# A change to a kernel

A Trainium2 kernel in raw Bass. Each change is traced through the code before it is run; then its result is given, and at the end why.

## The inputs

From the reference program:

~~~python
D_MODEL = 1024
BATCH = 1
SEQ = 256
DEPTH = 1
N_HEADS = 8
HEAD_DIM = 64
ATTN_WIDTH = N_HEADS * HEAD_DIM
CONV_WIDTH = D_MODEL // 2
CONV_KERNEL = 31
MOBA_BLOCK = 256
MOBA_TOPK = 3
Q_CHUNK = 64
D_FF = 4 * D_MODEL
EPS = 1e-6
IN_COLS = 3 * ATTN_WIDTH + 2 * CONV_WIDTH + 2 * D_MODEL
kernel_name = "hybrid_moba_conformer_conv_block"
_drawn_inputs = setup_inputs
def setup_inputs(seed: int = 0) -> dict:
    key = jax.random.key(seed)
    ks = jax.random.split(key, 20)
    n = jax.random.normal
    f = jnp.float32
    return {
        "x": n(ks[0], (BATCH, SEQ, D_MODEL), f),
        "g_mix": 1.0 + 0.02 * n(ks[1], (DEPTH, D_MODEL), f),
        "w_in": n(ks[2], (DEPTH, D_MODEL, IN_COLS), f) * D_MODEL ** -0.5,
        "b_glu": 0.02 * n(ks[3], (DEPTH, 2 * CONV_WIDTH), f),
        "w_dw": n(ks[4], (DEPTH, CONV_KERNEL, CONV_WIDTH), f) * CONV_KERNEL ** -0.5,
        "b_dw": 0.02 * n(ks[5], (DEPTH, CONV_WIDTH), f),
        "ln_g": 1.0 + 0.02 * n(ks[6], (DEPTH, CONV_WIDTH), f),
        "ln_b": 0.02 * n(ks[7], (DEPTH, CONV_WIDTH), f),
        "w_conv_pw": n(ks[8], (DEPTH, CONV_WIDTH, D_MODEL), f) * CONV_WIDTH ** -0.5,
        "b_conv_pw": 0.02 * n(ks[9], (DEPTH, D_MODEL), f),
        "w_attn_up": n(ks[10], (DEPTH, ATTN_WIDTH, D_MODEL), f) * ATTN_WIDTH ** -0.5,
        "w_out": n(ks[11], (DEPTH, D_MODEL, D_MODEL), f) * D_MODEL ** -0.5,
        "g_ffn": 1.0 + 0.02 * n(ks[12], (DEPTH, D_MODEL), f),
        "w_ff1": n(ks[13], (DEPTH, D_MODEL, D_FF), f) * D_MODEL ** -0.5,
        "w_ff2": n(ks[14], (DEPTH, D_FF, D_MODEL), f) * D_FF ** -0.5,
        "g_final": 1.0 + 0.02 * n(ks[15], (D_MODEL,), f),
    }
def setup_inputs(seed=0):
    import zlib
    import numpy as np
    out = dict(_drawn_inputs(seed))
    spreads = {}
    factors = {'g_mix': 6.01,
     'b_glu': 8.0,
     'b_dw': 12.966,
     'ln_g': 26.14,
     'ln_b': 26.5,
     'b_conv_pw': 18.977,
     'g_ffn': 8.832,
     'g_final': 8.102}
    for name, (base, spread) in spreads.items():
        noise = np.random.default_rng([zlib.crc32(name.encode()), seed]).standard_normal(out[name].shape)
        drawn = base * np.exp(spread * noise) if base else spread * noise
        out[name] = __import__('jax').numpy.asarray(drawn.astype(out[name].dtype))
    for name, factor in factors.items():
        out[name] = (out[name] * factor).astype(out[name].dtype)
    return out
~~~

## The kernel

This version passes the check below. Parts that the changes do not touch are left out, as marked.

~~~python
from contextlib import ExitStack
import concourse.bass as bass
from concourse import mybir
P = 128
T = 256
TT = T // P
D = 1024
KD = D // P
HEADS, HD = 8, 64
A = HEADS * HD
C = D // 2
CC = C // P
TAPS = 31
F = 4 * D
W = 512
HK = 4
EPS = 1e-6
SCALE = HD ** -0.5
MASKED = -1e30
SLOTS = 4
WARM = 7
AHEAD = 3
AHEAD_LOOP = 2
OUT_AT = (512, 608)
SCALED = ((0, 0, 512), (1, 0, 288), (1, 288, 608))
ORDER = [3, 4, 0, 1, 2, 5, 6, 7, 8]
UG, Q, K, V, GA, GC = 1, 2, 3, 4, 5, 7
U_ATTN = 2 * len(ORDER)
U_CONV = U_ATTN + 2
U_OUT = U_CONV + 2
U_FF = U_OUT + 4
FB = F // W
U_LOOP = U_FF + 2
U_LAST = U_LOOP + 4 * (FB - 1)
UNITS = U_LAST + 2
assert U_LOOP % SLOTS == 0
S_VEC = 1
GLU_AT = {2: 0, 4: 1}
Q_BANKS = (0, 1, 4, 5)
S_QSCALE, S_KT = 6, 8
S_ATT = 9
PAIRS = HEADS // 2
S_OLO = S_ATT + 6
S_GATE = 14
S_LN = 16
S_SILU = U_ATTN
CONV = [(tap, c) for tap in range(1, 10) for c in (0, 1)]
CONV += [(tap, c) for tap in range(1, 10) for c in (2, 3)]
CONV += [(tap, c) for tap in range(10, TAPS) for c in range(4)]
CONV_AT = {2: 6, 3: 12, 4: 9, 5: 9, 6: 9, 7: 7, 8: 6, 9: 5, 10: 8, 11: 11, 12: 12, 13: 11, 14: 10, 15: 5}
assert len(CONV) == sum(CONV_AT.values()) == (TAPS - 1) * 4
F32 = mybir.dt.float32
F32R = mybir.dt.float32r
BF16 = mybir.dt.bfloat16
ALU = mybir.AluOpType
ACT = mybir.ActivationFunctionType
AX = mybir.AxisListType
V_BGLU, V_BDW, V_LNG, V_LNB, V_GFFN = 0, 8, 12, 16, 20
VROWS = 28
DW_ROWS = 112
def conv_share(step):
    first = sum(CONV_AT[m] for m in CONV_AT if m < step)
    return range(first, first + CONV_AT.get(step, 0))
def conv_before(m):
    tap, c = CONV[m]
    return CONV.index((tap - 1, c)) if tap > 1 else None
def build(nc, x, g_mix, w_in, b_glu, w_dw, b_dw, ln_g, ln_b, w_conv_pw, b_conv_pw,
# ... lines 68 to 89 left out
    def glu_source(n, part):
        b, half = divmod(n, 2)
        col = (ORDER[0] + part) * W + b * W // 2
        return win_v[:, HK * half:HK * half + HK, col:col + W // 2]
    with ExitStack() as ctx:
        def sb(name, shape, dt=F32):
            return ctx.enter_context(nc.sbuf_tensor(name, shape, dt))
        def sem(name):
            return ctx.enter_context(nc.semaphore(name))
# ... lines 99 to 106 left out
        nat = sb("nat", [P, TT, D])
        gates = sb("gates", [P, 2, TT, D])
        v_nat = sb("v_nat", [P, TT, A])
        qk_t = sb("qk_t", [P, 2, CC, T])
        probs = sb("probs", [P, 768])
        probs_t = sb("probs_t", [P, 768])
        o_t = sb("o_t", [P, CC, T])
        PAD = TAPS - 1
# ... lines 115 to 135 left out
        smax = sb("smax", [P, PAIRS, 4])
# ... lines 137 to 141 left out
        vec_rows = o_t[0:VROWS, 0, 0:P]
        dw_rows = o_t[0:TAPS * CC, 1, 0:P]
        bias_bc = gfin_bc
        hid = nat[:, 0, :].rearrange("p (c t) -> p c t", c=4)
        hid_sq = nat[:, 1, :].rearrange("p (c t) -> p c t", c=4)
        silu_x = zn[:, :, :].rearrange("p t c -> p (t c)").rearrange("p (c t) -> p c t", c=CC)
        ps = ctx.enter_context(nc.psum_tensor("ps", [P, 8, W], F32))
        TB, SB0 = 4, 6
        def x_chunk(k):
            bank = (4, 5, 2, 2, 3, 3, 7, 7)[k]
            return ps[:, bank, k % 2 * T:k % 2 * T + T]
        def tile_chunks(bank, t):
            return ps[:, bank + t, :].rearrange("p (c t) -> p c t", c=4)
        def o_pair():
            return ps[:, TB + 1, T:2 * T]
        def chunks(bank):
            return ps[:, bank:bank + 2, :].rearrange("p b n -> p (b n)").rearrange("p (c t) -> p c t", c=4)
        raw_full = [sem(f"raw_full{i}") for i in range(SLOTS)]
# ... lines 160 to 195 left out
        evac = sem("evac")
# ... lines 197 to 220 left out
        exp_made = sem("exp_made")
        p_tr = sem("p_tr")
        pt_made = sem("pt_made")
        pv_done = sem("pv_done")
        rinv_made = sem("rinv_made")
        norm_made = sem("norm_made")
        ot_made = sem("ot_made")
# ... lines 228 to 258 left out
        def raw_count(n):
            return 16 * (n // SLOTS + 2)
        @block.sync
        def _(sp):
            def load(n, source):
                if n >= SLOTS:
                    sp.wait_ge(lo_made, n - SLOTS + 1)
                sp.dma_start(raw[:, n % SLOTS], source).then_inc(raw_full[n % SLOTS], 16)
            def load_halves(n, rows, full):
                for part in range(2):
                    sp.dma_start(raw[:, n, rows, part * W // 2:(part + 1) * W // 2],
                                 glu_source(n, part)[:, rows]).then_inc(full, 16)
# ... lines 271 to 320 left out
            def inverse_root(k, source, count):
                pool.wait_ge(ms_made, count)
                n = source.shape[1]
                nc.gpsimd.tensor_tensor(rstd[:, k, 0:n], source, half_neg[:, 0:n], ALU.pow).then_inc(rstd_made, 1)
# ... lines 325 to 328 left out
        def _(act):
# ... lines 330 to 333 left out
            def high(n):
                act.wait_ge(raw_full[n % SLOTS], raw_count(n))
                if n >= SLOTS:
                    act.wait_ge(used, n - SLOTS + 1)
                part = slice(0, HK) if n > 3 else slice(2, HK)
                nc.scalar.copy(w_hi[:, n % SLOTS, part], raw[:, n % SLOTS, part]).then_inc(hi_made, 1)
            act.wait_ge(zero_made, 1)
            nc.scalar.activation(first_sig[:], zero_b[:, 0:1], ACT.Sigmoid)
            def square_input(t):
                nc.scalar.activation(nat[:, t], res[:, t], ACT.Square, accum_out=sq_sum[:, 0, t:t + 1]).then_inc(sq_made, 1)
            act.wait_ge(gmix_tr, 1)
            nc.scalar.copy(gmix[:], ps[:, SB0, 0:KD]).then_inc(gmix_made, 1)
            act.wait_ge(gmix_made, 1)
            for pair in range(4):
                for k in (2 * pair, 2 * pair + 1):
                    act.wait_ge(x_tr, 1 if k == 0 else pair + 2)
                    nc.scalar.activation(a_hi[:, k], x_chunk(k), ACT.Copy, scale=gmix[:, k:k + 1]).then_inc(xt_hi, 1)
                if pair == 0:
                    act.wait_ge(first_full, 32)
                    nc.scalar.copy(w_hi[:, 0, 1], raw[:, 0, 1]).then_inc(first_hi[1], 1)
                if pair == 1:
                    high(0)
                if pair == 2:
                    act.wait_ge(second_full, 32)
                    nc.scalar.copy(w_hi[:, 1, 0:2], raw[:, 1, 0:2]).then_inc(second_hi, 1)
            high(1)
            act.wait_ge(third_full, 32)
            nc.scalar.copy(w_hi[:, 2, 0:2], raw[:, 2, 0:2]).then_inc(third_hi, 1)
            act.wait_ge(x_full[0], 16)
            square_input(0)
# ... lines 364 to 366 left out
            act.wait_ge(fourth_full, 32)
            nc.scalar.copy(w_hi[:, 3, 0:2], raw[:, 3, 0:2]).then_inc(fourth_hi, 1)
            def queries_out():
                act.wait_ge(used, 2 * Q + 2)
                for half in range(2):
                    bank = Q_BANKS[2 * half]
                    nc.scalar.copy(qk_t[:, 0, 2 * half:2 * half + 2], ps[:, bank:bank + 2, 0:T]).then_inc(q_made, 1)
            def take(b):
                bank = 2 * (b % 2)
                act.wait_ge(used, 2 * b + 2)
                if b == 0:
                    act.wait_ge(rstd_made, 1)
                if b == K:
                    act.wait_ge(glu_tr, CC)
                if b == GA:
                    dst, fn = gates[:, 0, :, 0:W], ACT.Copy
                elif b < 2 or b == K:
                    dst, fn = nat[:, :, (b % 2) * W:(b % 2) * W + W], ACT.Copy
                elif b == V:
                    dst, fn = v_nat[:], ACT.Copy
                else:
                    g, col = divmod(b - GA, 2)
                    dst, fn = gates[:, g, :, col * W:col * W + W], ACT.Sigmoid
                for t in range(TT):
                    last = nc.scalar.activation(dst[:, t], ps[:, bank + t], fn, scale=rstd[:, 0, t:t + 1])
                last.then_inc(evac, 1)
            def keys_out():
                act.wait_ge(k_tr, 1)
                nc.scalar.copy(qk_t[:, 1], chunks(SB0)).then_inc(k_made, 1)
            def exps(p):
                act.wait_ge(nbias_made, p + 1)
                for h in range(2):
                    nc.scalar.activation(probs[:, 256 * h:256 * h + 256], ps[:, SB0 + h, 0:256], ACT.Exp,
                                         bias=nbias[:, p, h:h + 1], scale=q_scale[:, 1:2], accum_out=psums[:, p, h:h + 1])
                for h in range(2):
                    last = nc.scalar.activation(probs[:, 512 + 128 * h:640 + 128 * h], ps[:, SB0 + h, 256:384],
                                                ACT.Exp, bias=nbias[:, p, 2 + h:3 + h], scale=q_scale[:, 0:1],
                                                accum_out=psums[:, p, 2 + h:3 + h])
                last.then_inc(exp_made, 1)
            def normalise(p):
                act.wait_ge(rinv_made, p + 1)
                act.wait_ge(exp_made, p + 1)
                for h in range(2):
                    part = probs[:, 256 * h:256 * h + 256]
                    nc.scalar.activation(part, part, ACT.Copy, scale=rinv[:, p, h:h + 1])
                for h in range(2):
                    part = probs[:, 512 + 128 * h:640 + 128 * h]
                    last = nc.scalar.activation(part, part, ACT.Copy, scale=rinv[:, p, 2 + h:3 + h])
                last.then_inc(norm_made, 1)
            def o_out(p):
                act.wait_ge(pv_done, p + 1)
                nc.scalar.copy(o_t[:, p], o_pair()).then_inc(ot_made, 1)
            def probs_out(p):
                act.wait_ge(p_tr, p + 1)
                if p:
                    act.wait_ge(pv_done, p)
                nc.scalar.copy(probs_t[:], ps[:, TB:TB + 2, :].rearrange("p b n -> p (b n)")[:, 0:768]).then_inc(pt_made, 1)
            def set_bias(col):
                act.wait_ge(bias_full, 16)
                for t in range(TT):
                    act.wait_ge(m_attn, 2 * col + t + 1)
                    nc.scalar.copy(ps[:, 2 * (1 - col) + t], bias_bc[:, col * W:col * W + W]).then_inc(bias_set, 1)
            for n in range(U_LOOP):
                if n == U_ATTN + 1:
                    set_bias(0)
                if n == S_VEC:
                    take(0)
                    act.wait_ge(vec_tr, 1)
                    nc.scalar.copy(vec[:], ps[:, SB0, P:P + VROWS]).then_inc(vec_made, 1)
                    act.wait_ge(dw_tr, 1)
                    nc.scalar.copy(dw[:], ps[:, SB0 + 1, P:P + TAPS * CC]).then_inc(vec_made, 1)
                    high(AHEAD)
                if n and n + AHEAD < U_LOOP + AHEAD_LOOP and n not in GLU_AT:
# ... lines 440 to 456 left out
                    keys_out()
                if n == 2 * Q + 1:
                    queries_out()
                elif n < U_ATTN and n % 2 == 1 and 0 < n // 2 < GA:
                    take(n // 2)
                if S_ATT + 2 <= n < S_ATT + 2 + PAIRS:
                    o_out(n - S_ATT - 2)
                if S_ATT + 1 <= n <= S_ATT + PAIRS:
                    probs_out(n - S_ATT - 1)
                if S_ATT <= n < S_ATT + PAIRS:
                    exps(n - S_ATT)
                    normalise(n - S_ATT)
                if n == S_ATT + PAIRS - 1:
                    take(GA)
                if n < U_ATTN and n % 2 == 1 and n // 2 > GA:
                    take(n // 2)
                if n == S_GATE:
                    act.wait_ge(evac, GA)
                    part = gates[:, 0, :, 0:W]
                    nc.scalar.activation(part, part, ACT.Sigmoid).then_inc(gate_made, 1)
                if n == S_OLO:
                    act.wait_ge(ot_made, PAIRS)
                    nc.scalar.copy(b_hi[:, 0:CC], o_t[:]).then_inc(o_hi, 1)
                if n == S_SILU:
                    for c in range(CC):
# ... lines 482 to 484 left out
                    for half in range(2):
                        act.wait_ge(silu_made, half + 1)
                        pair = slice(2 * half, 2 * half + 2)
                        nc.scalar.copy(b_hi[:, CC + 2 * half:CC + 2 * half + 2], silu_x[:, pair]).then_inc(cz_hi, 1)
                if n in (U_CONV + 1, U_OUT):
                    col, bank = n - U_CONV - 1, (TB, SB0)[n - U_CONV - 1]
                    for t in range(TT):
                        act.wait_ge(m_tr, 2 * col + t + 1)
                        nc.scalar.copy(a_hi[:, 4 * col:4 * col + 4, t * P:t * P + P], tile_chunks(bank, t)).then_inc(m_hi, 1)
                if n in (U_OUT + 3, U_FF):
                    half = 0 if n == U_OUT + 3 else 1
# ... lines 496 to 504 left out
            def cross_out(blocks, units):
                for half in range(2):
                    if half == 0:
                        act.wait_ge(ff1_half, blocks)
                    else:
                        act.wait_ge(used, units)
                    nc.scalar.copy(hid[:, 2 * half:2 * half + 2],
                                   ps[:, TB + 2 * half:TB + 2 * half + 2, T:2 * T]).then_inc(cross_made, 1)
            def hidden_high(dst, blocks):
                act.wait_ge(square_made, blocks)
                nc.scalar.copy(dst[:, 0:4], hid_sq).then_inc(f_hi, 1)
            act.wait_ge(sq_made, 2 * TT)
            act.wait_ge(ms_made, 3)
# ... lines 518 to 523 left out
            with act.Fori(0, FB - 1) as i:
                for j in range(4):
                    slot = (j + AHEAD_LOOP) % SLOTS
                    act.wait_ge(raw_full[slot], i * 16 + raw_count(U_LOOP + j + AHEAD_LOOP))
                    act.wait_ge(used, i * 4 + (U_LOOP + j + AHEAD_LOOP - SLOTS + 1))
                    nc.scalar.copy(w_hi[:, slot], raw[:, slot]).then_inc(hi_made, 1)
                    if j == 0:
                        act.wait_ge(used, i * 4 + U_LOOP)
# ... lines 532 to 540 left out
            def square_sum(count, t, part, sums):
                act.wait_ge(ff_done, count)
                nc.scalar.activation(nat[:, t, part], sums, ACT.Square, scale=rsq[:, t:t + 1],
                                     accum_out=sq_sum[:, 2, count - 1:count]).then_inc(sq_made, 1)
            def last_root():
                act.wait_ge(sq_made, 2 * TT + 5)
                act.wait_ge(mean_part, 3)
                nc.scalar.activation(root[:], sq_sum[:, 2, 4:5], ACT.Sqrt, bias=sq_sum[:, 1, 3:4],
                                     scale=1.0 / D).then_inc(root_made, 1)
            def scaled_out(t, at):
                act.wait_ge(rstd_made, 3 + t)
                act.wait_ge(y_scaled, 2 + 3 * t)
                nc.scalar.activation(res[:, t, at:D], gates[:, 0, t, at:D], ACT.Copy,
                                     scale=rstd[:, 3 + t, 0:1]).then_inc(out_made_act, 1)
                act.wait_ge(out_made_act, t + 1)
                act.dma_start(out_v[:, t, at:D], res[:, t, at:D]).then_inc(stored, 16)
# ... lines 557 to 566 left out
        def _(dve):
            def low(n):
                dve.wait_ge(hi_made, n + 1)
                nc.vector.tensor_tensor(w_lo[:, n % SLOTS], raw[:, n % SLOTS], w_hi[:, n % SLOTS].bitcast(F32),
                                        ALU.subtract).then_inc(lo_made, 1)
            nc.vector.memset(zero_b[:], 0.0).then_inc(zero_made, 1)
            def low_pair(n, pair, made):
                part = slice(2 * pair, 2 * pair + 2)
                nc.vector.tensor_tensor(w_lo[:, n, part], raw[:, n, part], w_hi[:, n, part].bitcast(F32),
                                        ALU.subtract).then_inc(made, 1)
# ... lines 577 to 581 left out
            for pair in range(4):
                for k in (2 * pair, 2 * pair + 1):
                    dve.wait_ge(xt_hi, k + 1 if pair == 0 else 2 * pair + 2)
                    nc.vector.scalar_tensor_tensor(out=a_lo[:, k], in0=x_chunk(k), scalar=gmix[:, k:k + 1],
                                                   in1=a_hi[:, k].bitcast(F32), op0=ALU.mult,
# ... lines 587 to 611 left out
            def conv_products(step):
                for m in conv_share(step):
                    tap, c = CONV[m]
                    if tap == 1:
                        dve.wait_ge(conv_first, c + 1)
                    else:
                        dve.wait_ge(conv_step, conv_before(m) + 1)
                    w = tap * CC + c
                    nc.vector.scalar_tensor_tensor(out=conv[:, c], in0=z[:, c, tap:tap + T], scalar=dw[:, w:w + 1],
                                                   in1=conv[:, c], op0=ALU.mult, op1=ALU.add).then_inc(conv_step, 1)
            def row_max(p):
                dve.wait_ge(scored, p + 1)
                dve.wait_ge(mask_made, 1)
                diagonals = ps[:, SB0:SB0 + 2, P:3 * P]
                nc.vector.tensor_tensor(diagonals, diagonals, mask[:].rearrange("p (h s) k -> p h (s k)", h=1).to_broadcast([P, 2, 2 * P]),
                                        ALU.add).then_inc(masked, 1)
                dve.wait_ge(masked, p + 1)
                nc.vector.tensor_reduce(smax[:, p, 0:2], ps[:, SB0:SB0 + 2, 0:256], AX.X,
                                        ALU.max).then_inc(max_made, 1)
                nc.vector.tensor_reduce(smax[:, p, 2:4], ps[:, SB0:SB0 + 2, 256:384], AX.X,
                                        ALU.max).then_inc(max_made, 1)
                dve.wait_ge(max_made, 2 * p + 2)
                nc.vector.tensor_tensor(nbias[:, p], smax[:, p], q_neg[:], ALU.mult).then_inc(nbias_made, 1)
            def inverse(p):
                dve.wait_ge(exp_made, p + 1)
                nc.vector.reciprocal(rinv[:, p], psums[:, p]).then_inc(rinv_made, 1)
            def tile_products(n, t):
                if t == 0:
                    dve.wait_ge(tile_done, n - U_CONV + 1)
                else:
                    dve.wait_ge(used, n + 1)
            for n in range(U_LOOP):
                if n in GLU_AT:
                    dve.wait_ge(vec_made, 2)
                    for c in (2 * GLU_AT[n], 2 * GLU_AT[n] + 1):
                        dve.wait_ge(glu_sig, c + 1)
                        nc.vector.scalar_tensor_tensor(out=z[:, c, PAD:PAD + T], in0=ps[:, TB + c, 0:T],
                                                       scalar=vec[:, V_BGLU + c:V_BGLU + c + 1], in1=conv[:, c],
                                                       op0=ALU.add, op1=ALU.mult).then_inc(z_made, 1)
                    dve.wait_ge(z_made, 2 * GLU_AT[n] + 2)
                    dve.wait_ge(const_made, 4)
                if n == S_QSCALE:
                    dve.wait_ge(rstd_made, 1)
                    nc.vector.tensor_scalar(q_scale[:], rstd[:, 0, 0:TT], SCALE, None, ALU.mult).then_inc(q_scaled, 1)
                    for at, t in ((0, 1), (2, 0)):
                        nc.vector.tensor_scalar(q_neg[:, at:at + 2], rstd[:, 0, t:t + 1].to_broadcast([P, 2]), -SCALE, None,
                                                ALU.mult).then_inc(q_scaled, 1)
                if n == S_ATT:
                    dve.wait_ge(q_scaled, 3)
                if S_ATT <= n < S_ATT + PAIRS:
                    row_max(n - S_ATT)
                if n == S_LN:
                    dve.wait_ge(conv_tr, 1)
                    for t in range(TT):
                        nc.vector.bn_stats(stats[:, t], ps[:, TB + t]).then_inc(ln_chain, 1)
                    dve.wait_ge(ln_chain, TT)
                    for t in range(TT):
                        last = nc.vector.bn_aggr(mean_var[:, t], stats[:, t])
                    last.then_inc(zn_made, 1)
                    dve.wait_ge(zn_made, 1)
                    nc.vector.tensor_scalar(ln_var[:], mean_var[:, :, 1], EPS, None, ALU.add).then_inc(ms_made, 1)
                    dve.wait_ge(rstd_made, 2)
                    for t in range(TT):
# ... lines 675 to 692 left out
                if n in (U_ATTN, U_ATTN + 1):
                    col = n - U_ATTN
                    dve.wait_ge(used, n + 1)
                    dve.wait_ge(evac, len(ORDER) - 1)
                    dve.wait_ge(gate_made, 1)
                    for t in range(TT):
# ... lines 699 to 739 left out
                    conv_products(n)
                if n and n + AHEAD < U_LOOP + AHEAD_LOOP:
                    low(n + AHEAD)
                if S_ATT <= n < S_ATT + PAIRS:
                    inverse(n - S_ATT)
                if n != S_OLO:
                    conv_products(n)
                if n == S_OLO:
# ... lines 748 to 750 left out
            def hidden_sum(crosses):
                for half in range(2):
                    pair = slice(2 * half, 2 * half + 2)
                    dve.wait_ge(cross_made, crosses + (half + 1))
                    nc.vector.tensor_tensor(hid[:, pair], ps[:, TB + 2 * half:TB + 2 * half + 2, 0:T], hid[:, pair],
                                            ALU.add).then_inc(sum_made, 1)
            def hidden_square(blocks):
                dve.wait_ge(sum_made, blocks * 2)
                nc.vector.scalar_tensor_tensor(out=hid_sq, in0=hid, scalar=0.0, in1=hid, op0=ALU.max,
                                               op1=ALU.mult).then_inc(square_made, 1)
            def hidden_low(hi, lo, blocks):
                dve.wait_ge(f_hi, blocks)
                nc.vector.tensor_tensor(lo[:, 0:4], hid_sq, hi[:, 0:4].bitcast(F32), ALU.subtract).then_inc(f_lo, 1)
# ... lines 764 to 780 left out
            def scale_gain(count, t, part, sums):
                dve.wait_ge(sq_made, 2 * TT + count)
                nc.vector.scalar_tensor_tensor(out=gates[:, 0, t, part], in0=sums, scalar=rsq[:, t:t + 1],
                                               in1=gfin_bc[:, part], op0=ALU.mult, op1=ALU.mult).then_inc(y_scaled, 1)
            def first_mean(count, t):
                dve.wait_ge(sq_made, 2 * TT + count)
                nc.vector.tensor_scalar(sq_sum[:, 1, 2 + t:3 + t], sq_sum[:, 2, count - 1:count], 1.0 / D, EPS,
                                        ALU.mult, ALU.add).then_inc(mean_part, 1)
            def next_mean(count, t, parts, dst):
                dve.wait_ge(sq_made, 2 * TT + count)
                dve.wait_ge(mean_part, parts)
                return nc.vector.scalar_tensor_tensor(out=dst, in0=sq_sum[:, 2, count - 1:count], scalar=1.0 / D,
                                                      in1=sq_sum[:, 1, 2 + t:3 + t], op0=ALU.mult, op1=ALU.add)
            def final_scale(t):
                dve.wait_ge(rstd_made, 3 + t)
                for tile, low, high in SCALED:
                    if tile == t:
                        nc.vector.tensor_scalar(res[:, t, low:high], gates[:, 0, t, low:high], rstd[:, 3 + t, 0:1], None,
                                                ALU.mult).then_inc(out_made, 1)
# ... lines 800 to 815 left out
        def _(pe):
            def transpose(dst, src):
                return nc.tensor.transpose(dst, src, ident[0:src.shape[0], 0:src.shape[0]])
            def transpose_chunks(bank, source):
                for c in range(4):
                    for t in range(TT):
                        last = transpose(chunks(bank)[:, c, t * P:t * P + P], source(t, c))
                return last
            def products(slot, k, hi, lo, bank, t, start, stop, seeded=False):
                dst = ps[:, bank]
                tok = slice(t * P, t * P + P)
                nc.tensor.matmul(dst, lo[:, tok], w_hi[:, slot, k], start=start, stop=False, skip_group_check=seeded)
                nc.tensor.matmul(dst, hi[:, tok], w_hi[:, slot, k], start=False, stop=False, skip_group_check=seeded)
                return nc.tensor.matmul(dst, hi[:, tok], w_lo[:, slot, k], start=False, stop=stop, skip_group_check=seeded)
            def weights(n):
                pe.wait_ge(hi_made, n + 1)
                pe.wait_ge(lo_made, n + 1)
            def unit(n, hi, lo, first, bank, start, stop, between=None, place=HK - 1, tiles=False,
                     seeded=False):
                weights(n)
                for t in range(TT):
                    for k in range(HK):
                        last = products(n % SLOTS, k, hi[:, first + k], lo[:, first + k], bank(t), t,
                                        start and k == 0, stop and k == HK - 1, seeded)
                        if tiles and t == 0 and k == HK - 1:
                            last.then_inc(tile_done, 1)
                        if t == 0 and k == place and between is not None:
                            between()
                last.then_inc(used, 1)
# ... lines 845 to 848 left out
            pe.wait_ge(gmix_full, 16)
            transpose(ps[:, SB0, 0:KD], gmix_rows).then_inc(gmix_tr, 1)
            for t in range(TT):
                pe.wait_ge(x_full[t], 16)
# ... lines 853 to 857 left out
            pe.wait_ge(gmix_made, 1)
            transpose(ps[:, SB0, P:P + VROWS], vec_rows).then_inc(vec_tr, 1)
            def half_products(n, k, a, start=False):
                for t in range(TT):
                    nc.tensor.matmul(ps[:, t], a[:, HK * n + k, t * P:t * P + P], w_hi[:, n, k], start=start, stop=False)
            def high_products(n, k):
                half_products(n, k, a_lo)
                half_products(n, k, a_hi)
            def low_products(n, k):
                for t in range(TT):
                    tok = slice(t * P, t * P + P)
                    last = nc.tensor.matmul(ps[:, t], a_hi[:, HK * n + k, tok], w_lo[:, n, k], start=False,
                                            stop=n == 1 and k == HK - 1)
                return last
# ... lines 872 to 901 left out
                last = low_products(1, k)
            last.then_inc(used, 1)
            def scores(p):
                for s, at, keys in ((1, 0, 256), (0, 256, 128)):
                    for h in range(2):
                        rows = slice(HD * h, HD * h + HD)
                        last = nc.tensor.matmul(ps[:, SB0 + h, at:at + keys], qk_t[rows, 0, p, s * P:s * P + P],
                                                qk_t[rows, 1, p, 0:keys], start=True, stop=True)
                last.then_inc(scored, 1)
            def probs_transposed(p):
                pe.wait_ge(norm_made, p + 1)
                if p:
                    pe.wait_ge(pt_made, p)
                if p > 1:
                    pe.wait_ge(ot_made, 2)
                for h in range(2):
                    for blk, at in enumerate((512 + P * h, 256 * h, 256 * h + P)):
                        o = (3 * h + blk) * P
                        last = transpose(ps[:, TB + o // W, o % W:o % W + P], probs[:, at:at + P])
                last.then_inc(p_tr, 1)
            def values(p):
                pe.wait_ge(pt_made, p + 1)
                if p:
                    pe.wait_ge(ot_made, p)
                for kb in range(2):
                    for h in range(2):
                        head = slice(HD * (2 * p + h), HD * (2 * p + h) + HD)
                        at = 3 * h * P + 2 * P * kb
                        last = nc.tensor.matmul(o_pair()[HD * h:HD * h + HD, kb * P:T], v_nat[:, kb, head],
                                                probs_t[:, at:at + T - kb * P], start=kb == 0, stop=kb == 1)
                last.then_inc(pv_done, 1)
            def glu_transposed(hb):
                pe.wait_ge(vec_made, 2)
                pe.wait_ge(evac, hb + 1)
                for c in (2 * hb, 2 * hb + 1):
                    for part in range(2):
                        for t in range(TT):
                            col = hb * W + part * (W // 2) + c % 2 * P
                            last = transpose(ps[:, TB + c, part * T + t * P:part * T + t * P + P], nat[:, t, col:col + P])
                    last.then_inc(glu_tr, 1)
            def queries(n):
                weights(n)
                for c in range(CC):
                    if n == 2 * Q and c == 2:
                        pe.wait_ge(z_made, 2)
                    cols = slice(c * P, c * P + P)
                    for k in range(HK):
                        kk = HK * (n % 2) + k
                        dst = ps[:, Q_BANKS[c], 0:T]
                        nc.tensor.matmul(dst, w_hi[:, n % SLOTS, k, cols], a_lo[:, kk], start=kk == 0, stop=False)
                        nc.tensor.matmul(dst, w_hi[:, n % SLOTS, k, cols], a_hi[:, kk], start=False, stop=False)
                        last = nc.tensor.matmul(dst, w_lo[:, n % SLOTS, k, cols], a_hi[:, kk], start=False,
                                                stop=kk == KD - 1)
                    if n == 2 * Q and c == 1:
                        glu_transposed(GLU_AT[n])
                last.then_inc(used, 1)
            for n in range(1, U_ATTN):
                b, half = divmod(n, 2)
                if half == 0 and b >= 2:
                    pe.wait_ge(evac, b - 1 if b <= V - 1 else b - 2)
                if n == 2 * V:
                    pe.wait_ge(q_made, 2)
                if n == 2:
                    pe.wait_ge(third_lo, 1)
                if n == 3:
                    pe.wait_ge(fourth_lo, 1)
                if b == Q:
                    queries(n)
                elif n > 1:
                    unit(n, a_hi, a_lo, HK * half, lambda t: 2 * (b % 2) + t, half == 0, half == 1,
                         (lambda: glu_transposed(GLU_AT[n])) if n in GLU_AT else None)
                if n == S_VEC:
                    pe.wait_ge(dw_full, 16 * 2)
                    transpose(ps[:, SB0 + 1, P:P + TAPS * CC], dw_rows).then_inc(dw_tr, 1)
                if n == S_KT:
                    pe.wait_ge(evac, K)
                    pe.wait_ge(z_made, CC)
                    transpose_chunks(SB0, lambda t, c: nat[:, t, W + c * P:W + c * P + P]).then_inc(k_tr, 1)
                if n == S_ATT:
                    pe.wait_ge(k_made, 1)
                    pe.wait_ge(q_made, 2)
                if n == S_ATT + 2:
                    pe.wait_ge(evac, V)
                if n == S_ATT + PAIRS - 1:
                    values(n - S_ATT - 2)
                if S_ATT <= n < S_ATT + PAIRS:
                    if n > S_ATT:
                        pe.wait_ge(exp_made, n - S_ATT)
                    scores(n - S_ATT)
                if S_ATT + 1 <= n <= S_ATT + PAIRS:
                    probs_transposed(n - S_ATT - 1)
                if S_ATT + 2 <= n < S_ATT + 2 + PAIRS and n != S_ATT + PAIRS - 1:
                    values(n - S_ATT - 2)
                if n == S_LN:
                    pe.wait_ge(conv_step, (TAPS - 1) * CC)
                    pe.wait_ge(ot_made, PAIRS)
                    for t in range(TT):
                        for c in range(CC):
                            last = transpose(ps[:, TB + t, c * P:c * P + P], conv[:, c, t * P:t * P + P])
                    last.then_inc(conv_tr, 1)
            def zn_transposed():
                pe.wait_ge(zn_made, 1 + TT)
                transpose_chunks(SB0, lambda t, c: zn[:, t, c * P:c * P + P]).then_inc(zn_tr, 1)
            def merged_transposed(col, bank):
                for t in range(TT):
                    pe.wait_ge(merged, 2 * col + t + 1)
                    for c in range(4):
                        last = transpose(tile_chunks(bank, t)[:, c], nat[:, t, col * W + c * P:col * W + c * P + P])
                    last.then_inc(m_tr, 1)
            def res_transposed(col):
                pe.wait_ge(res2, 2 * col + 2)
                for c in range(4):
                    for t in range(TT):
                        last = nc.tensor.matmul(chunks(2 - 2 * col)[:, c, t * P:t * P + P],
                                                res[:, t, col * W + c * P:col * W + c * P + P], ident[:], is_transpose=True,
                                                start=c % 2 == 0 and t == 0, stop=c % 2 == 1 and t == 1)
                last.then_inc(h_tr, 1)
            for col in range(2):
                pe.wait_ge(o_lo, 1)
                pe.wait_ge(evac, len(ORDER) - 2 + col)
                unit(U_ATTN + col, b_hi, b_lo, 0, lambda t: 2 * (1 - col) + t, True, True,
                     zn_transposed if U_ATTN + col == S_SILU else None)
# ... lines 1024 to 1028 left out
            for half in range(2):
                for col in range(2):
# ... lines 1031 to 1035 left out
                    unit(U_OUT + 2 * half + col, a_hi, a_lo, HK * half, lambda t: 2 * (1 - col) + t, half == 0, half == 1,
                         ((lambda: merged_transposed(1, SB0)) if half == 0 and col == 0 else
                          (lambda: res_transposed(0)) if half == 1 and col == 1 else None),
                         place=1 if half == 1 else HK - 1, tiles=True)
            def up(slot, j, between=None, place=1, sums=None, groups=(range(4),)):
                for group in groups:
                    for c in group:
# ... lines 1043 to 1097 left out
_INS = ['x', 'g_mix', 'w_in', 'b_glu', 'w_dw', 'b_dw', 'ln_g', 'ln_b', 'w_conv_pw', 'b_conv_pw',
        'w_attn_up', 'w_out', 'g_ffn', 'w_ff1', 'w_ff2', 'g_final']
_OUTS = [((1, 256, 1024), 'float32')]
def kernel(**inputs):
# ... lines 1102 to 1107 left out
    for name in _INS:
        a = _np.ascontiguousarray(inputs[name])
        arrays[f"in_{name}_dram"] = a
        args.append(nc.dram_tensor(f"in_{name}_dram", a.shape, _mybir.dt.from_np(a.dtype), kind="ExternalInput").ap())
    for i, (shape, dtype) in enumerate(_OUTS):
        dt = _mybir.dt.from_np(_np.dtype(dtype))
        args.append(nc.dram_tensor(f"out_{i}_dram", shape, dt, kind="ExternalOutput").ap())
# ... lines 1115 to 1119 left out
~~~

## The check

Each version is built for the chip and then run in the instruction-level simulator with its race detector on. The run must end, and the outputs must be finite and agree with the reference within bounds. A version can fail by a data race, a semaphore race, a deadlock, NaN or inf, wrong values, a read of memory that it has not written, or a refusal by the build. The simulator fills memory that was never written with NaN and refuses most reads of bytes that still belong to an earlier tile.

## Change 1, to the kernel above

~~~diff
--- before.py
+++ after.py
@@ -38,16 +38,19 @@
 GLU_AT = {2: 0, 4: 1}
 Q_BANKS = (0, 1, 4, 5)
 S_QSCALE, S_KT = 6, 8
-S_ATT = 9
+S_SCORES = {9: (0, 1), 12: (2, 3)}
+S_PROBS = {10: 0, 11: 1, 13: 2, 14: 3}
+S_VALUES = (12, 14)
+INVERSES = (9, 10, 12, 13)
 PAIRS = HEADS // 2
-S_OLO = S_ATT + 6
+S_OLO = 15
 S_GATE = 14
 S_LN = 16
 S_SILU = U_ATTN
 CONV = [(tap, c) for tap in range(1, 10) for c in (0, 1)]
 CONV += [(tap, c) for tap in range(1, 10) for c in (2, 3)]
 CONV += [(tap, c) for tap in range(10, TAPS) for c in range(4)]
-CONV_AT = {2: 6, 3: 12, 4: 9, 5: 9, 6: 9, 7: 7, 8: 6, 9: 5, 10: 8, 11: 11, 12: 12, 13: 11, 14: 10, 15: 5}
+CONV_AT = {2: 6, 3: 12, 4: 9, 5: 9, 6: 9, 7: 7, 8: 6, 9: 4, 10: 6, 11: 8, 12: 14, 13: 14, 14: 11, 15: 5}
 assert len(CONV) == sum(CONV_AT.values()) == (TAPS - 1) * 4
 F32 = mybir.dt.float32
 F32R = mybir.dt.float32r
@@ -142,6 +145,8 @@
         vec_rows = o_t[0:VROWS, 0, 0:P]
         dw_rows = o_t[0:TAPS * CC, 1, 0:P]
         bias_bc = gfin_bc
+        probs_of = (probs[:], nat[:, 0, 0:768])
+        probs_t_of = (probs_t[:], nat[:, 1, 0:768])
         hid = nat[:, 0, :].rearrange("p (c t) -> p c t", c=4)
         hid_sq = nat[:, 1, :].rearrange("p (c t) -> p c t", c=4)
         silu_x = zn[:, :, :].rearrange("p t c -> p (t c)").rearrange("p (c t) -> p c t", c=CC)
@@ -152,8 +157,16 @@
             return ps[:, bank, k % 2 * T:k % 2 * T + T]
         def tile_chunks(bank, t):
             return ps[:, bank + t, :].rearrange("p (c t) -> p c t", c=4)
-        def o_pair():
-            return ps[:, TB + 1, T:2 * T]
+        def pair_banks(p):
+            return (TB, SB0)[p % 2]
+        def o_pair(p):
+            if p < 2:
+                return ps[:, 2, p * T:p * T + T]
+            return ps[:, pair_banks(p) + 1, T:2 * T]
+        def o_group(group):
+            if group == 0:
+                return ps[:, 2].rearrange("p (c t) -> p c t", c=2)
+            return ps[:, TB + 1:SB0 + 2:2, T:2 * T]
         def chunks(bank):
             return ps[:, bank:bank + 2, :].rearrange("p b n -> p (b n)").rearrange("p (c t) -> p c t", c=4)
         raw_full = [sem(f"raw_full{i}") for i in range(SLOTS)]
@@ -395,11 +408,12 @@
                 nc.scalar.copy(qk_t[:, 1], chunks(SB0)).then_inc(k_made, 1)
             def exps(p):
                 act.wait_ge(nbias_made, p + 1)
+                bank, rows = pair_banks(p), probs_of[p % 2]
                 for h in range(2):
-                    nc.scalar.activation(probs[:, 256 * h:256 * h + 256], ps[:, SB0 + h, 0:256], ACT.Exp,
+                    nc.scalar.activation(rows[:, 256 * h:256 * h + 256], ps[:, bank + h, 0:256], ACT.Exp,
                                          bias=nbias[:, p, h:h + 1], scale=q_scale[:, 1:2], accum_out=psums[:, p, h:h + 1])
                 for h in range(2):
-                    last = nc.scalar.activation(probs[:, 512 + 128 * h:640 + 128 * h], ps[:, SB0 + h, 256:384],
+                    last = nc.scalar.activation(rows[:, 512 + 128 * h:640 + 128 * h], ps[:, bank + h, 256:384],
                                                 ACT.Exp, bias=nbias[:, p, 2 + h:3 + h], scale=q_scale[:, 0:1],
                                                 accum_out=psums[:, p, 2 + h:3 + h])
                 last.then_inc(exp_made, 1)
@@ -407,20 +421,21 @@
                 act.wait_ge(rinv_made, p + 1)
                 act.wait_ge(exp_made, p + 1)
                 for h in range(2):
-                    part = probs[:, 256 * h:256 * h + 256]
+                    part = probs_of[p % 2][:, 256 * h:256 * h + 256]
                     nc.scalar.activation(part, part, ACT.Copy, scale=rinv[:, p, h:h + 1])
                 for h in range(2):
-                    part = probs[:, 512 + 128 * h:640 + 128 * h]
+                    part = probs_of[p % 2][:, 512 + 128 * h:640 + 128 * h]
                     last = nc.scalar.activation(part, part, ACT.Copy, scale=rinv[:, p, 2 + h:3 + h])
                 last.then_inc(norm_made, 1)
-            def o_out(p):
-                act.wait_ge(pv_done, p + 1)
-                nc.scalar.copy(o_t[:, p], o_pair()).then_inc(ot_made, 1)
+            def o_out(group):
+                act.wait_ge(pv_done, group + 1)
+                nc.scalar.copy(o_t[:, 2 * group:2 * group + 2], o_group(group)).then_inc(ot_made, 1)
             def probs_out(p):
                 act.wait_ge(p_tr, p + 1)
-                if p:
-                    act.wait_ge(pv_done, p)
-                nc.scalar.copy(probs_t[:], ps[:, TB:TB + 2, :].rearrange("p b n -> p (b n)")[:, 0:768]).then_inc(pt_made, 1)
+                if p > 1:
+                    act.wait_ge(pv_done, 1)
+                bank = pair_banks(p)
+                nc.scalar.copy(probs_t_of[p % 2], ps[:, bank:bank + 2, :].rearrange("p b n -> p (b n)")[:, 0:768]).then_inc(pt_made, 1)
             def set_bias(col):
                 act.wait_ge(bias_full, 16)
                 for t in range(TT):
@@ -457,17 +472,27 @@
                     keys_out()
                 if n == 2 * Q + 1:
                     queries_out()
-                elif n < U_ATTN and n % 2 == 1 and 0 < n // 2 < GA:
+                elif n < U_ATTN and n % 2 == 1 and 0 < n // 2 <= GA:
                     take(n // 2)
-                if S_ATT + 2 <= n < S_ATT + 2 + PAIRS:
-                    o_out(n - S_ATT - 2)
-                if S_ATT + 1 <= n <= S_ATT + PAIRS:
-                    probs_out(n - S_ATT - 1)
-                if S_ATT <= n < S_ATT + PAIRS:
-                    exps(n - S_ATT)
-                    normalise(n - S_ATT)
-                if n == S_ATT + PAIRS - 1:
-                    take(GA)
+                if n in S_VALUES:
+                    if n == S_VALUES[1]:
+                        probs_out(3)
+                    o_out(S_VALUES.index(n))
+                if n == 9:
+                    exps(0)
+                    normalise(0)
+                if n == 10:
+                    exps(1)
+                    normalise(1)
+                    probs_out(0)
+                if n == 11:
+                    probs_out(1)
+                if n == 12:
+                    for p in (2, 3):
+                        exps(p)
+                        normalise(p)
+                if n == 13:
+                    probs_out(2)
                 if n < U_ATTN and n % 2 == 1 and n // 2 > GA:
                     take(n // 2)
                 if n == S_GATE:
@@ -475,7 +500,7 @@
                     part = gates[:, 0, :, 0:W]
                     nc.scalar.activation(part, part, ACT.Sigmoid).then_inc(gate_made, 1)
                 if n == S_OLO:
-                    act.wait_ge(ot_made, PAIRS)
+                    act.wait_ge(ot_made, 2)
                     nc.scalar.copy(b_hi[:, 0:CC], o_t[:]).then_inc(o_hi, 1)
                 if n == S_SILU:
                     for c in range(CC):
@@ -622,13 +647,14 @@
             def row_max(p):
                 dve.wait_ge(scored, p + 1)
                 dve.wait_ge(mask_made, 1)
-                diagonals = ps[:, SB0:SB0 + 2, P:3 * P]
+                bank = pair_banks(p)
+                diagonals = ps[:, bank:bank + 2, P:3 * P]
                 nc.vector.tensor_tensor(diagonals, diagonals, mask[:].rearrange("p (h s) k -> p h (s k)", h=1).to_broadcast([P, 2, 2 * P]),
                                         ALU.add).then_inc(masked, 1)
                 dve.wait_ge(masked, p + 1)
-                nc.vector.tensor_reduce(smax[:, p, 0:2], ps[:, SB0:SB0 + 2, 0:256], AX.X,
+                nc.vector.tensor_reduce(smax[:, p, 0:2], ps[:, bank:bank + 2, 0:256], AX.X,
                                         ALU.max).then_inc(max_made, 1)
-                nc.vector.tensor_reduce(smax[:, p, 2:4], ps[:, SB0:SB0 + 2, 256:384], AX.X,
+                nc.vector.tensor_reduce(smax[:, p, 2:4], ps[:, bank:bank + 2, 256:384], AX.X,
                                         ALU.max).then_inc(max_made, 1)
                 dve.wait_ge(max_made, 2 * p + 2)
                 nc.vector.tensor_tensor(nbias[:, p], smax[:, p], q_neg[:], ALU.mult).then_inc(nbias_made, 1)
@@ -656,10 +682,10 @@
                     for at, t in ((0, 1), (2, 0)):
                         nc.vector.tensor_scalar(q_neg[:, at:at + 2], rstd[:, 0, t:t + 1].to_broadcast([P, 2]), -SCALE, None,
                                                 ALU.mult).then_inc(q_scaled, 1)
-                if n == S_ATT:
+                if n in S_SCORES:
                     dve.wait_ge(q_scaled, 3)
-                if S_ATT <= n < S_ATT + PAIRS:
-                    row_max(n - S_ATT)
+                    for p in S_SCORES[n]:
+                        row_max(p)
                 if n == S_LN:
                     dve.wait_ge(conv_tr, 1)
                     for t in range(TT):
@@ -740,8 +766,8 @@
                     conv_products(n)
                 if n and n + AHEAD < U_LOOP + AHEAD_LOOP:
                     low(n + AHEAD)
-                if S_ATT <= n < S_ATT + PAIRS:
-                    inverse(n - S_ATT)
+                if n in INVERSES:
+                    inverse(INVERSES.index(n))
                 if n != S_OLO:
                     conv_products(n)
                 if n == S_OLO:
@@ -902,34 +928,30 @@
                 last = low_products(1, k)
             last.then_inc(used, 1)
             def scores(p):
+                if p > 1:
+                    pe.wait_ge(pt_made, p - 1)
                 for s, at, keys in ((1, 0, 256), (0, 256, 128)):
                     for h in range(2):
                         rows = slice(HD * h, HD * h + HD)
-                        last = nc.tensor.matmul(ps[:, SB0 + h, at:at + keys], qk_t[rows, 0, p, s * P:s * P + P],
+                        last = nc.tensor.matmul(ps[:, pair_banks(p) + h, at:at + keys], qk_t[rows, 0, p, s * P:s * P + P],
                                                 qk_t[rows, 1, p, 0:keys], start=True, stop=True)
                 last.then_inc(scored, 1)
             def probs_transposed(p):
                 pe.wait_ge(norm_made, p + 1)
-                if p:
-                    pe.wait_ge(pt_made, p)
-                if p > 1:
-                    pe.wait_ge(ot_made, 2)
                 for h in range(2):
                     for blk, at in enumerate((512 + P * h, 256 * h, 256 * h + P)):
                         o = (3 * h + blk) * P
-                        last = transpose(ps[:, TB + o // W, o % W:o % W + P], probs[:, at:at + P])
+                        last = transpose(ps[:, pair_banks(p) + o // W, o % W:o % W + P], probs_of[p % 2][:, at:at + P])
                 last.then_inc(p_tr, 1)
             def values(p):
                 pe.wait_ge(pt_made, p + 1)
-                if p:
-                    pe.wait_ge(ot_made, p)
                 for kb in range(2):
                     for h in range(2):
                         head = slice(HD * (2 * p + h), HD * (2 * p + h) + HD)
                         at = 3 * h * P + 2 * P * kb
-                        last = nc.tensor.matmul(o_pair()[HD * h:HD * h + HD, kb * P:T], v_nat[:, kb, head],
-                                                probs_t[:, at:at + T - kb * P], start=kb == 0, stop=kb == 1)
-                last.then_inc(pv_done, 1)
+                        last = nc.tensor.matmul(o_pair(p)[HD * h:HD * h + HD, kb * P:T], v_nat[:, kb, head],
+                                                probs_t_of[p % 2][:, at:at + T - kb * P], start=kb == 0, stop=kb == 1)
+                return last
             def glu_transposed(hb):
                 pe.wait_ge(vec_made, 2)
                 pe.wait_ge(evac, hb + 1)
@@ -961,6 +983,8 @@
                     pe.wait_ge(evac, b - 1 if b <= V - 1 else b - 2)
                 if n == 2 * V:
                     pe.wait_ge(q_made, 2)
+                if n == S_VALUES[1]:
+                    pe.wait_ge(ot_made, 1)
                 if n == 2:
                     pe.wait_ge(third_lo, 1)
                 if n == 3:
@@ -969,7 +993,8 @@
                     queries(n)
                 elif n > 1:
                     unit(n, a_hi, a_lo, HK * half, lambda t: 2 * (b % 2) + t, half == 0, half == 1,
-                         (lambda: glu_transposed(GLU_AT[n])) if n in GLU_AT else None)
+                         (lambda: glu_transposed(GLU_AT[n])) if n in GLU_AT else
+                         (lambda: probs_transposed(3)) if n == S_VALUES[1] else None)
                 if n == S_VEC:
                     pe.wait_ge(dw_full, 16 * 2)
                     transpose(ps[:, SB0 + 1, P:P + TAPS * CC], dw_rows).then_inc(dw_tr, 1)
@@ -977,24 +1002,22 @@
                     pe.wait_ge(evac, K)
                     pe.wait_ge(z_made, CC)
                     transpose_chunks(SB0, lambda t, c: nat[:, t, W + c * P:W + c * P + P]).then_inc(k_tr, 1)
-                if n == S_ATT:
+                if n == S_VALUES[0]:
+                    pe.wait_ge(evac, GA)
+                if n in S_VALUES:
+                    group = S_VALUES.index(n)
+                    values(2 * group)
+                    values(2 * group + 1).then_inc(pv_done, 1)
+                if n in S_SCORES:
                     pe.wait_ge(k_made, 1)
                     pe.wait_ge(q_made, 2)
-                if n == S_ATT + 2:
-                    pe.wait_ge(evac, V)
-                if n == S_ATT + PAIRS - 1:
-                    values(n - S_ATT - 2)
-                if S_ATT <= n < S_ATT + PAIRS:
-                    if n > S_ATT:
-                        pe.wait_ge(exp_made, n - S_ATT)
-                    scores(n - S_ATT)
-                if S_ATT + 1 <= n <= S_ATT + PAIRS:
-                    probs_transposed(n - S_ATT - 1)
-                if S_ATT + 2 <= n < S_ATT + 2 + PAIRS and n != S_ATT + PAIRS - 1:
-                    values(n - S_ATT - 2)
+                    for p in S_SCORES[n]:
+                        scores(p)
+                if n in S_PROBS and S_PROBS[n] < 3:
+                    probs_transposed(S_PROBS[n])
                 if n == S_LN:
                     pe.wait_ge(conv_step, (TAPS - 1) * CC)
-                    pe.wait_ge(ot_made, PAIRS)
+                    pe.wait_ge(ot_made, 2)
                     for t in range(TT):
                         for c in range(CC):
                             last = transpose(ps[:, TB + t, c * P:c * P + P], conv[:, c, t * P:t * P + P])
~~~

### Trace

1. Hunks in order.
 - Constants: `S_ATT` goes; `S_SCORES`, `S_PROBS`, `S_VALUES`, `INVERSES` come. `S_OLO` stays 15. `CONV_AT` is reshuffled.
 - `probs_of`, `probs_t_of`: odd pairs use `nat[:, 0, 0:768]` and `nat[:, 1, 0:768]`.
 - `pair_banks`: banks 4,5 for even pairs, 6,7 for odd. `o_pair`: bank 2 for pairs 0 and 1, else the upper half of bank 5 or 7. `o_group` reads two pairs.
 - ScalarE `exps`, `normalise`, `o_out`, `probs_out`: new buffers and banks; `ot_made` now reaches 2.
 - ScalarE loop: `take(GA)` becomes the ordinary take at n=11; attention calls are pinned to 9..14.
 - `o_hi` waits `ot_made` 2.
 - VectorE `row_max`: bank by pair, two pairs per step at 9 and 12; `inverse` at the steps of `INVERSES`.
 - TensorE `scores`, `probs_transposed`, `values`: waits removed or replaced; `pv_done` once per group; new call sites; `ot_made` 1 before unit 14; `S_LN` waits `ot_made` 2.

2. `CONV_AT` sum: 6+12+9+9+9+7+6+4+6+8+14+14+11+5 = 120, and (31-1)*4 = 120. The assert holds. Each product with `tap` above 1 still waits `conv_before(m) + 1`, and those with `tap == 1` wait `conv_first`, so the redistribution does not change its order.

3. Can `scores(0)` overwrite live data in banks 4,5? Those held the queries, copied out by `queries_out`, and `pe.wait_ge(q_made, 2)` stands before the loop over `S_SCORES[9]`. The GLU products were read from banks 4..7, and `pe.wait_ge(z_made, CC)` at n=8 precedes. `scores(1)` writes 6,7, which held the keys: `pe.wait_ge(k_made, 1)` covers that.

4. Does `exps(1)` write `nat` while the keys in `nat[:, t, W:]` are still read? `exps(1)` waits `nbias_made` 2, which follows `scored` 2, which follows `k_made`, which follows `k_tr` on the transposes that read those bytes. The chain closes. Beside the odd pairs' own `probs_transposed` and `values`, the later printed TensorE readers of `nat` are `merged_transposed`, far behind pair 3; the VectorE lines that write the merged values are left out, but they follow `dve.wait_ge(used, n + 1)` at n=18, past `values(3)`.

5. Bank 2 for pairs 0 and 1: unit 10/11 (b=5, GA) accumulates in banks 2,3. `take(5)` runs on ScalarE at n=11 and raises `evac` to 5 (b = 0, 1, 3, 4, 5). At n=12 TensorE has `pe.wait_ge(evac, GA)` = 5 ahead of `values(0)`. Unit 14 (b=7) reuses banks 2,3, behind `pe.wait_ge(ot_made, 1)`. Accumulation in the bank: `values(0)` finishes its kb=1 matmuls before `values(1)` starts, so a cleared written-bit hurts nothing; the Trainium skill page on PSUM says the first matmul of a group clears bits, not data.

6. First attention steps across the engines, by hand.
 - TensorE n=9: unit 9, `scores(0)`, `scores(1)`.
 - VectorE n=9: `row_max(0)`, `row_max(1)`, `low(12)`, `inverse(0)`.
 - ScalarE n=9: the high copy for 12 (call in the partly left-out block), `take(4)`, `exps(0)`, `normalise(0)`.
 `low(12)` waits `hi_made` 13, met by ScalarE earlier in the same trip. `inverse(0)` waits `exp_made` 1, then `normalise(0)` gets `rinv_made` 1. This moves.
 - n=10: ScalarE makes high 13, `exps(1)`, and `normalise(1)` waits `rinv_made` 2; VectorE does `low(13)` (needs `hi_made` 14, present), then `inverse(1)`. It moves. `probs_out(0)` needs `p_tr` 1 from TensorE n=10, after `norm_made` 1.
 - n=11: `take(5)`, `probs_out(1)` with `p_tr` 2; TensorE supplies it after unit 11.

7. n=12, same exercise.
 - TensorE: unit 12, `values(0)`, `values(1)` (`pt_made` 2 present), `pv_done` 1, then `scores(2)` (`pt_made` 1) and `scores(3)` (`pt_made` 2). `scored` reaches 4.
 - ScalarE: high 15, `o_out(0)` on `pv_done` 1, then `for p in (2, 3): exps(p); normalise(p)`.
 - VectorE: `row_max(2)`, `row_max(3)`, `low(15)` (needs `hi_made` 16), `inverse(2)`, conv share; then trip 13.
 `normalise(2)` gets `rinv_made` 3 from `INVERSES.index(12)` = 2. `exps(3)` has `nbias_made` 4, so `exp_made` reaches 4. `normalise(3)` then waits `rinv_made` 4, still inside ScalarE's trip 12.

8. Who gives `rinv_made` 4? `inverse(3)`, at `INVERSES.index(13)` = 3, in VectorE's trip 13. In that trip the printed order is `if n and n + AHEAD < U_LOOP + AHEAD_LOOP: low(n + AHEAD)` and only then `if n in INVERSES: inverse(...)`. So `low(16)` stands in front, and its first line is `dve.wait_ge(hi_made, n + 1)`, that is `hi_made` 17.

9. Can `hi_made` be 17 while ScalarE sits in trip 12? Each `high(n)` adds one. `high(0)` and `high(1)` are printed before the loop, `high(AHEAD)` = `high(3)` at n=1, and the per-trip branch `if n and n + AHEAD < U_LOOP + AHEAD_LOOP and n not in GLU_AT` guards the rest; its body is left out. The guard fixes the index: its last trip, n = U_LOOP - 2, gives unit U_LOOP + 1, and the later `Fori` begins at U_LOOP + AHEAD_LOOP = U_LOOP + 2. With one per trip that is `high(n + AHEAD)`, so trip 12 ends the count at 16 (units 0..15), and `high(16)` belongs to trip 13. 13 is not in `GLU_AT`, so the exception does not move it.
 The cycle: ScalarE `normalise(3)` waits for VectorE `inverse(3)`; VectorE is in `low(16)` waiting for ScalarE `high(16)`; that lies behind `normalise(3)` in ScalarE's own stream. No other printed line increments `hi_made` before the later `Fori`, nor `rinv_made` for pair 3. It does not depend on timing.

10. Would TensorE release anything? Its n=13 `weights(13)` needs `hi_made` 14 and `lo_made` 14, both present, so unit 13 runs, then `probs_transposed(2)` on `norm_made` 3. Unit 14 needs `ot_made` 1 and is also free; between its products `probs_transposed(3)` waits `norm_made` 4, which never arrives. TensorE joins the halt.

11. Remaining places. `o_group(1)`, slice 5:8:2, selects banks 5 and 7, columns 256:512, the places of `o_pair(2)` and `o_pair(3)`. Score columns 256:384 of those banks were already read by `exps`. `probs_out(2)` overwrites `probs_t` behind `pv_done` 1. On these printed lines no earlier unordered access appears, and each operand is on an engine that may touch its memory.

12. Weighing: the bank and buffer moves through n=12 are ordered by printed waits. The certain fault is the cycle of steps 7 to 9 at pair 3, met on every schedule. What remains uncertain is the left-out body of the ScalarE branch that calls `high`, though its guard and loop bounds pin the index. The forecast is a hang, with ScalarE in `normalise(3)` and VectorE in `low(16)`.

Verdict before the run: it deadlocks (chance of passing: 5 in 100).

### Result

The version deadlocked.

~~~text
DeadlockException: Deadlock detected!
simulate(): machine quiescent with 54 timeline(s) still parked — deadlock:
  core 0 I-108: parked on SemWait { wait: SyncWait { sync_type: semaphore, id: 130, ant_name: Some("lo_made"), wait_mode: sem_ge_imm, wait_value: Some(17), wait_reg: None }, receive_overhead_ns: 0 }
  core 0 I-1719: parked on SemWait { wait: SyncWait { sync_type: semaphore, id: 173, ant_name: Some("norm_made"), wait_mode: sem_ge_imm, wait_value: Some(4), wait_reg: None }, receive_overhead_ns: 29 }
~~~

## Trying a fix

Steps 7 to 9 found this fault: ScalarE's trip 12 holds `normalise(3)` until `inverse(3)`, which stands behind `low(16)`. `norm_made` 4 is the TensorE wait in `probs_transposed(3)`; `lo_made` 17 fits the sync engine's `load(20)`. Pair 3 must follow trip 13's high copy, matching `INVERSES`.

~~~diff
--- before.py
+++ after.py
@@ -489,8 +489,9 @@
                     probs_out(1)
                 if n == 12:
-                    for p in (2, 3):
-                        exps(p)
-                        normalise(p)
+                    exps(2)
+                    normalise(2)
                 if n == 13:
+                    exps(3)
+                    normalise(3)
                     probs_out(2)
                 if n < U_ATTN and n % 2 == 1 and n // 2 > GA:
~~~

ScalarE now leaves trip 12 after pair 2 and makes `hi_made` 17 in trip 13, so `low(16)` passes before `inverse(3)` must answer `normalise(3)`. `probs_out(2)` needs `p_tr` 3 and `pv_done` 1, which `o_out(0)` already waited for in trip 12, and `probs_transposed(3)` in unit 14 gets `norm_made` 4. The order of the four pairs and all counts stay. The remaining risk is a race over the reused banks or `nat` that the deadlock hid; the printed waits seem to cover both, so a pass is likely. Chance of passing: 88 in 100.

The patched version passed the check.

The pass confirms that the patch removes the deadlock at pair 3, in the simulator only: the patched version was not run on a chip. It cures the fault and gives up only having pair 3's exponentials and normalisation in trip 12. "Pair 3 must follow trip 13's high copy" is too strong: calling `inverse(3)` in VectorE's trip 12, after `inverse(2)`, would also break the cycle. That copy's place rests on a left-out body.

## Why change 1 failed

Each engine's block waits in its own order, so a call that waits for another engine needs an increment that the other engine can reach without anything that stands behind this call in its own engine's stream, which here was trip n+1. Before the change `normalise(p)` and `inverse(p)` stood in the same trip, and the `low` ahead of `inverse(p)` needed a high copy of that trip or earlier. A chip with the same streams would hang as well (not run); the Trainium skill page "Debugging Trainium Hangs" names unsatisfiable semaphore waits as a cause.

The trace in hindsight. Steps 7 to 9 decided it, and their conclusion holds. Step 10's prediction that TensorE joins the halt in `probs_transposed(3)` was borne out.

Step 9's words that the branch "guards the rest" are too wide: the guard leaves out trips 2 and 4 and starts at unit 4, so the high copies of units 2, 5 and 7 must come from left-out lines outside it. The place of `high(16)` does not change by this. Step 9 rested on a left-out body, taking the call to be `high(n + AHEAD)` before the attention calls. The pass of the patched version fits that order, since high 16 has to precede `normalise(3)` in trip 13. It also supports steps 3 to 5 and 11 for the simulator, as the patch leaves those banks and buffers alone.

To carry over. When per-trip calls on two in-order engines are rescheduled, check that a moved wait is not met only by an increment that the other engine issues behind a wait on work that stands later in the first engine's own stream, whether in the same trip or a later one.
